# A change to a kernel

A Trainium2 kernel in raw Bass. Each change is traced through the code before it is run; then its result is given, and at the end why.

## The inputs

From the reference program:

~~~python
D_MODEL = 1024
BATCH = 1
SEQ = 256
DEPTH = 1
D_MIX = D_MODEL
RWKV_WIDTH = D_MIX // 2
RWKV_HEAD_DIM = 64
RWKV_HEADS = RWKV_WIDTH // RWKV_HEAD_DIM
DECAY_LORA = 64
ICLR_LORA = 64
GATE_LORA = 128
GLA_V_WIDTH = D_MIX - RWKV_WIDTH
GLA_HEADS = 4
GLA_DV = GLA_V_WIDTH // GLA_HEADS
GLA_DK = GLA_DV // 2
GLA_K_WIDTH = GLA_HEADS * GLA_DK
GLA_GATE_LORA = 16
GLA_TAU = 16.0
GLA_CHUNK = 16
N_GROUPS = 4
EXPERTS_PER_GROUP = 8
N_EXPERTS = N_GROUPS * EXPERTS_PER_GROUP
TOP_K = 2
D_EXPERT = 512
MOE_BLOCK = 128
RMS_EPS = 1e-6
RWKV_GN_EPS = 64e-5
RWKV_SPLITS = (RWKV_WIDTH, RWKV_WIDTH, RWKV_WIDTH, DECAY_LORA, DECAY_LORA, ICLR_LORA, ICLR_LORA, GATE_LORA)
GLA_SPLITS = (GLA_K_WIDTH, GLA_K_WIDTH, GLA_V_WIDTH, GLA_GATE_LORA, GLA_GATE_LORA, GLA_V_WIDTH)
RWKV_COLS = sum(RWKV_SPLITS)
D_IN_PROJ = RWKV_COLS + sum(GLA_SPLITS)
DEPTH_2 = 2
N_EVEN = (DEPTH_2 + 1) // 2
N_ODD = DEPTH_2 // 2
Q_BLOCK = 128
EPS = 1e-6
SB_HEADS = 8
SB_HEAD_DIM = 64
MLA_HEADS = 8
def setup_inputs(seed=0):
    out = dict(first_inputs(seed))
    for name, value in second_inputs(seed + 1).items():
        if name != "x":
            out[name + "_2"] = value
    return out
def setup_inputs(seed=0):
    import zlib
    import numpy as np
    out = dict(_drawn_inputs(seed))
    spreads = {}
    factors = {'rw_ln_b': 4.122,
     'moe_b_coarse': 3.5,
     'moe_b_fine': 3.016,
     'att_q_latent_norm_2': 5.425,
     'att_kv_latent_norm_2': 3.754,
     'att_q_norm_2': 3.385,
     'att_k_norm_2': 4.162,
     'ssm_norm_2': 42.958,
     'ssm_a_re_2': 200.0,
     'dffn_norm_2': 5.68,
     'moe_norm_2': 4.348,
     'ssm_a_im_2': 2.9,
     'ssm_log_dt_2': 2.913,
     'ssm_b_re_2': 2.863,
     'ssm_b_im_2': 3.255,
     'ssm_c_re_2': 2.995,
     'ssm_c_im_2': 2.827}
    for name, (base, spread) in spreads.items():
        noise = np.random.default_rng([zlib.crc32(name.encode()), seed]).standard_normal(out[name].shape)
        drawn = base * np.exp(spread * noise) if base else spread * noise
        out[name] = jnp.asarray(drawn.astype(out[name].dtype))
    for name, factor in factors.items():
        out[name] = (out[name] * factor).astype(out[name].dtype)
    return out
~~~

## The kernel

This version passes the check below. Parts that the changes do not touch are left out, as marked.

~~~python
from contextlib import ExitStack
import numpy as np
import concourse.bass as bass
from concourse import mybir
F32 = mybir.dt.float32
ALU = mybir.AluOpType
ACT = mybir.ActivationFunctionType
AXX = mybir.AxisListType.X
P = 128
T = 256
TT = T // P
D = 1024
KT = D // P
CH = 64
NCH = T // CH
# ... lines 16 to 20 left out
W = NH * HD
# ... lines 22 to 33 left out
N_E1, F1 = 32, 512
# ... lines 35 to 40 stand in the diff
                  ("ln2", 8), ("att", 8), ("qlat", 2), ("kvlat", 1), ("dffn", 8), ("ssm", 8), ("moe", 8),
# ... lines 42 to 44 left out
NPAR = _n
# ... lines 46 to 52 left out
def constants():
# ... lines 54 to 56 left out
    up = same & (r < c)
# ... lines 58 to 65 left out
    k["levf"] = np.concatenate(lev, 1)
    k["levb"] = np.concatenate([m.T for m in lev], 1)
# ... lines 68 to 73 stand in the diff
    k["eye2"] = (r % HD) == i[None, :HD]
    k["causal"] = np.where(c <= r, 0.0, -1e30)
# ... lines 76 to 88 left out
class Ring:
    def __init__(self, banks, filled, emptied, stages):
        self.banks, self.filled, self.emptied = banks, filled, emptied
        self.at, n = {}, 0
        for name, count in stages:
            self.at[name] = n
            n += count
        self.total = n
    def bank(self, n):
        return self.banks[n % 4]
    def claim(self, pe, n):
        if n >= 4:
            pe.wait_ge(self.emptied, n - 3)
        return self.banks[n % 4]
    def take(self, eng, n):
        eng.wait_ge(self.filled, n + 1)
        return self.banks[n % 4]
    def landed(self, eng, n):
        eng.wait_ge(self.emptied, n + 1)
class Own:
    def __init__(self, eng, sem):
        self.eng, self.sem, self.n = eng, sem, 0
    def __call__(self, ins):
        ins.then_inc(self.sem, 1)
        self.n += 1
        return self.n
    def settle(self):
        if self.n:
            self.eng.wait_ge(self.sem, self.n)
def block_kernel(nc, a, out):
    ctx = ExitStack()
    with ctx:
        def sb(name, shape, dt=F32, stack=None):
            return (stack or ctx).enter_context(nc.sbuf_tensor(name, shape, dt))
        def sem(name):
            return ctx.enter_context(nc.semaphore(name))
        par = sb("par", [P, NPAR])
        rows = sb("rows", [P, NROW])
        con = sb("con", [P, NCONST])
        x_sb = sb("x_sb", [P, TT, D])
        xn = sb("xn", [P, TT, D])
        hT = sb("hT", [P, KT, T])
        st = sb("st", [P, 96])
        slot = [sb(f"slot{i}", [P, KT, FC]) for i in range(3)]
        def pcol(name, i=0, n=1):
            o = PAR[name][0] + i
            return par[:, o:o + n]
# ... lines 136 to 138 left out
        def cst(name, i=0, n=None):
            o, m = C0[name]
            n = m if n is None else n
            return con[:, o + i * n:o + i * n + n]
        ident = cst("ident")
        psum = [ctx.enter_context(nc.psum_tensor(f"ps{i}", [P, 512], F32)) for i in range(8)]
# ... lines 145 to 170 left out
        a2 = sb("a2", [P, W], stack=rw)
# ... lines 172 to 188 left out
        X = sca[:, 0, :].rearrange("p (h c) -> p h c", h=NH)
# ... lines 190 to 195 left out
        S = sb("S", [P, NCH, 4, HD], stack=rw)
# ... lines 197 to 201 left out
        lat = sb("lat", [P, TT, 416], stack=att)
# ... lines 203 to 232 left out
        ffn = ExitStack()
        sg = sb("sg", [P, 2, T], stack=ffn)
        hact = sb("hact", [P, 2, 4, T], stack=ffn)
        wr = sb("wr", [P, KT, 48], stack=ffn)
        lg = sb("lg", [P, TT, 36], stack=ffn)
# ... lines 238 to 243 stand in the diff
        lora_in = sem("lora_in")
# ... lines 245 to 247 left out
        slot_in = [sem(f"slot_in{i}") for i in range(6)]
        v_filled, v_emptied = sem("v_filled"), sem("v_emptied")
        s_filled, s_emptied = sem("s_filled"), sem("s_emptied")
# ... lines 251 to 276 left out
        p_ready = sem("p_ready")
# ... lines 278 to 283 stand in the diff
        s5_h = sem("s5_h")
# ... lines 285 to 290 left out
        V = Ring(psum[0:4], v_filled, v_emptied, [
            ("ln1", 4), ("gl_z", 2)]
# ... lines 293 to 310 stand in the diff
            loads[name] = (i, uses[i])
# ... lines 312 to 314 left out
        moe1_use = list(uses)
# ... lines 316 to 321 left out
                use(f"f{u}_{j}", 3 * (u % 2) + j)
# ... lines 323 to 328 stand in the diff
            return slot[i]
        win = a["w_in"][0].rearrange("(t p) n -> p t n", p=P)
        ROOTS = ["ln1", "gla", "kk", "gn", "ln2", "lnf", "att", "lat", "heads", "dffn", "ssm", "moe"]
        NORMS = ["ln1", "ln2", "att", "dffn", "ssm", "moe"]
        block = ctx.enter_context(nc.Block())
# ... lines 334 to 341 stand in the diff
            sp.dma_start(par[:], a["par"]).then_inc(misc_in, 16)
            sp.dma_start(con[:], a["con"]).then_inc(misc_in, 16)
# ... lines 344 to 346 left out
            sp.dma_start(rows[:], a["rows"].partition_broadcast(P)).then_inc(misc_in, 16)
            sp.dma_start(gw2[:], a["gw2"]).then_inc(misc_in, 16)
# ... lines 349 to 352 left out
            sp.wait_ge(mixed, 1)
            sp.dma_start(w2[:], a["w2"]).then_inc(lora_in, 16)
            sp.dma_start(a2[:], a["a2"]).then_inc(lora_in, 16)
            sp.dma_start(g2[:], a["rw_g2"][0]).then_inc(lora_in, 16)
            load("r3", win[:, :, 1536:RW_COLS], V, V.at["rw_p"] + 1)
            wo = a["w_out"][0].rearrange("(t p) n -> p t n", p=P)
            load("o0", wo[:, :, 0:512], V, V.at["rw_p"] + 3)
            load("o1", wo[:, :, 512:1024], V, V.at["rw_p"] + 5)
# ... lines 361 to 375 stand in the diff
            unit(0, g1[0], u1[0], d1[0], None, None)
            unit(1, g1[1], u1[1], d1[1], None, None)
            with sp.Fori(1, N_E1 // 2) as i:
                for s in range(2):
                    e = 2 * i + s
# ... lines 381 to 424 stand in the diff
                    n = 2 * i + s
                    e, c = n // NFC, (n % NFC) * FC
# ... lines 427 to 433 stand in the diff
        @block.tensor
        def _(pe):
            def mm(o, l, r, start=True, stop=True):
                return nc.tensor.matmul(o, l, r, start=start, stop=stop)
# ... lines 438 to 446 left out
            def project_T(o, w, c, width=P):
                for k in range(KT):
                    last = mm(o, w[:, k, c:c + width], hT[:, k, :], k == 0, k == KT - 1)
                return last
# ... lines 451 to 468 left out
            project_T(S_.claim(pe, S_.at["gl_g"])[0:32, 0:T], w, 0, 32).then_inc(S_.filled, 1)
# ... lines 470 to 478 left out
            for d in range(DIRS):
# ... lines 480 to 507 left out
                for e in range(2):
                    b = V.claim(pe, V.at[f"gl{d}_y"] + e)
                    o = 64 * e
                    for t in range(TT):
                        for k in range(2):
                            h, q = 2 * k + e, (2 * t + k) * P
                            for c in range(2):
                                g = 2 * t + c
                                first = g == order[0]
# ... lines 517 to 693 left out
            def out_proj(names, n):
                for c, name in enumerate(names):
                    w = arrived(pe, name)
# ... lines 697 to 728 stand in the diff
            pe.wait_ge(router_in, 16)
            b = V.claim(pe, V.at["route1"])
# ... lines 731 to 737 stand in the diff
            for i in range(2):
# ... lines 739 to 745 left out
            for t in range(TT):
                project(S_.claim(pe, S_.at["sv"] + t)[:, :], w, t, 0, 512).then_inc(S_.filled, 1)
            w = arrived(pe, "a3")
            for t in range(TT):
                project(S_.claim(pe, S_.at["lat"] + t)[:, 0:416], w, t, 0, 416).then_inc(S_.filled, 1)
# ... lines 751 to 780 left out
            for h in range(NH):
# ... lines 782 to 790 left out
                mm(b[:, T:2 * T], cst("after"), lf[:, 1, :]).then_inc(V.filled, 1)
# ... lines 792 to 801 left out
            for h in range(NH):
# ... lines 803 to 813 left out
                nc.tensor.transpose(b[:, 2 * P:3 * P], za[:, 0, T + P:2 * T], ident).then_inc(S_.filled, 1)
# ... lines 815 to 827 left out
            turn(V.at["dffn"])
# ... lines 829 to 835 stand in the diff
            w = arrived(pe, "s0")
# ... lines 837 to 860 left out
            for t in range(TT):
                for c in range(2):
                    for r, ring in ((1, S_), (0, V)):
# ... lines 864 to 867 left out
                        last.then_inc(ring.filled, 1)
# ... lines 869 to 872 left out
            b = V.claim(pe, V.at["route2"])
# ... lines 874 to 880 stand in the diff
            def f(o, i, func, bias=0.0, scale=1.0, **k):
                return nc.scalar.activation(o, i, func, bias=bias, scale=scale, **k)
            def root(name, o, i):
                act.wait_ge(meansq, ROOTS.index(name) + 1)
# ... lines 885 to 898 left out
            for t in range(TT):
                b = S_.take(act, S_.at["gl_og"] + t)
                f(ogs[:, t, :], b[:, :], ACT.Silu).then_inc(S_.emptied, 1)
# ... lines 902 to 926 left out
            for d in range(DIRS):
# ... lines 928 to 944 left out
                for t in range(TT):
# ... lines 946 to 953 left out
# ... lines 954 to 973 stand in the diff
                empty(S_.at["sqk"] + j, (sqkT[:, 2 * j:2 * j + 2, :].rearrange("p a b -> p (a b)"), whole,
# ... lines 975 to 996 left out
            for h in range(NH):
# ... lines 998 to 1004 left out
                if h % 2:
# ... lines 1006 to 1012 stand in the diff
# ... lines 1013 to 1025 left out
            root("moe", st[:, 4:6], st[:, 2:4])
            act.wait_ge(logit_max, 2)
# ... lines 1028 to 1035 stand in the diff
            vec = nc.vector
            def tt(o, x, y, op):
                return vec.tensor_tensor(o, x, y, op)
            def ts(o, x, s1, op0, s2=None, op1=None):
                return vec.tensor_scalar(o, x, s1, s2, op0, op1) if op1 is not None else \
                    vec.tensor_scalar(o, x, s1, None, op0)
            def stt_(o, x, s, y, op0, op1):
                return vec.scalar_tensor_tensor(out=o, in0=x, scalar=s, in1=y, op0=op0, op1=op1)
            def do(ins):
                own(ins)
                own.settle()
            def signal(ins, s, value):
                ins.then_inc(s, 1)
                dve.wait_ge(s, value)
# ... lines 1050 to 1055 left out
            def rooted_(name):
                dve.wait_ge(rooted, ROOTS.index(name) + 1)
            def mean_square(name, i, o, n, eps):
                signal(ts(o, i, 1.0 / n, ALU.mult, eps, ALU.add), meansq, ROOTS.index(name) + 1)
            def norm(name, dst=None):
# ... lines 1061 to 1068 left out
                for t in range(TT):
                    ins = ts((dst or xn)[:, t, :], x_sb[:, t, :], st[:, 6 + t:7 + t], ALU.mult)
                    if t == 0 or dst is not None:
                        own(ins)
                if dst is None:
                    ins.then_inc(normed, 1)
# ... lines 1075 to 1360 left out
            do(ts(st[:, 18:20], st[:, 18:20], 1.0, ALU.add))
            do(tt(st[:, 18:20], st[:, 18:20], st[:, 12:14], ALU.mult))
# ... lines 1363 to 1387 stand in the diff
            turned(V.at["att"], "att")
            S_.landed(dve, S_.at["lat"] + 1)
# ... lines 1390 to 1404 left out
            for k in range(3):
                j = V.at["lat"] + k // 2
                b = V.take(dve, j)
                ins = ts(latT[:, k, :], b[:, (k % 2) * T:(k % 2) * T + T],
                         pcol("qlat", k) if k < 2 else pcol("kvlat"), ALU.mult)
                if k:
                    ins.then_inc(V.emptied, 1)
# ... lines 1412 to 1485 left out
            for h in range(NH):
# ... lines 1487 to 1491 left out
                tt(za[:, 1, T + P:2 * T], b[:, T + P:2 * T], cst("causal"), ALU.add).then_inc(V.emptied, 1)
# ... lines 1493 to 1501 left out
                signal(ts(za[:, 0, T:2 * T], za[:, 0, T:2 * T], st[:, 29:30], ALU.mult), p_ready, h + 1)
            add_out(V.at["wout2"])
# ... lines 1504 to 1511 stand in the diff
# ... lines 1512 to 1586 left out
            for j in range(16):
# ... lines 1588 to 1591 left out
                v0, v1 = vst[:, 0, :], vst[:, 1, :]
# ... lines 1593 to 1631 left out
            vec.tensor_copy(lm[:, :, 0:8], b[:, 0:16].rearrange("p (t c) -> p t c", t=TT)).then_inc(V.emptied, 1)
# ... lines 1633 to 1638 left out
            do(ts(st[:, 18:20], st[:, 18:20], 1.0, ALU.add))
# ... lines 1640 to 1652 stand in the diff
        "ssm_w_glu_2", "moe_router_2", "moe_w_gate_2", "moe_w_up_2", "moe_w_down_2"]
def layout(x):
    col = lambda v: v.reshape(-1, P).T
    f = np.float32
    par = [x["ln1_w"], x["rw_mu"], x["rw_w0_f"], x["rw_w0_b"], x["rw_a0_f"], x["rw_a0_b"], x["rw_k_k"],
# ... lines 1658 to 1667 left out
    for r, (b, c) in enumerate((("ssm_b_re_2", "ssm_c_re_2"), ("ssm_b_im_2", "ssm_c_im_2"))):
        bb = x[b][0].reshape(4, 4, 2, 64, 16)
        cc = x[c][0].reshape(16, 2, 16, 64)
# ... lines 1671 to 1698 left out
~~~

## The check

Each version is built for the chip and then run in the instruction-level simulator with its race detector on. The run must end, and the outputs must be finite and agree with the reference within bounds. A version can fail by a data race, a semaphore race, a deadlock, NaN or inf, wrong values, a read of memory that it has not written, or a refusal by the build. The simulator fills memory that was never written with NaN and refuses most reads of bytes that still belong to an earlier tile. The race detector takes semaphore waits and drains, with what follows from them, as order. Queue order serves between TensorE's matmuls and transposes, except in the row-tile case below; on another engine it does not order a compute instruction's write after an earlier compute instruction's read, whatever the distance. It also counts as data races, when nothing orders them, two engines on one PSUM bank and 32-partition quadrant, reads included; two matmuls from different row tiles of one tiling mode into one bank and quadrant; and two Pool instructions in which different Q7 cores both read or both write the same 16 partitions, the cores being counted from each operand's start partition. A wait on an engine's compute instruction covers its earlier compute instructions. Most reads of SBUF or PSUM bytes last written under another tensor's name are refused, padding included.

## Change 1, to the kernel above

~~~diff
--- before.py
+++ after.py
@@ -35,6 +35,7 @@
 N_E2, F2 = 8, 3584
 FC = 512
 NFC = F2 // FC
+CAP = P
 PAR = {}
 _n = 0
 for _name, _c in (("ln1", 8), ("mu", 15), ("w0", 8), ("a0", 8), ("k_k", 4), ("k_a", 4), ("r_k", 4), ("gb", 4),
@@ -68,6 +69,7 @@
     k["headones"] = (r // HD) == (c // HD)
     t = np.arange(T)
     k["reset"] = np.concatenate([np.tile(t % CH != 0, (P, 1)), np.tile(t % CH != CH - 1, (P, 1))], 1)
+    k["iota"] = np.tile(np.arange(CAP), (P, 1))
     k["before"] = r < c
     k["after"] = r > c
     k["ones"] = np.ones((P, P))
@@ -238,6 +240,17 @@
         lm = sb("lm", [P, TT, 32], stack=ffn)
         top = sb("top", [P, TT, 8], stack=ffn)
         wexp = sb("wexp", [P, TT, N_E1], stack=ffn)
+        msk = sb("msk", [P, TT, N_E1], stack=ffn)
+        rank = sb("rank", [P, TT, N_E1], stack=ffn)
+        cnt = sb("cnt", [P, 2], stack=ffn)
+        over = sb("over", [P, 1], mybir.dt.int32, stack=ffn)
+        sel = sb("sel", [P, 2, TT, CAP], stack=ffn)
+        selT = sb("selT", [CAP, T], stack=ffn)
+        xgT = sb("xgT", [P, 2, KT, CAP], stack=ffn)
+        sgx = sb("sgx", [CAP, FC], stack=ffn)
+        hsb = sb("hsb", [CAP, FC], stack=ffn)
+        hTs = sb("hTs", [P, 4, CAP], stack=ffn)
+        yacc = sb("yacc", [CAP, D], stack=ffn)
         ffn.close()
         misc_in = sem("misc_in")
         x_in = sem("x_in")
@@ -278,6 +291,10 @@
         logit_max = sem("logit_max")
         logit_exp = sem("logit_exp")
         silu_done = sem("silu_done")
+        ranked = sem("ranked")
+        route_known = sem("route_known")
+        gu_read = sem("gu_read")
+        down_read = sem("down_read")
         s5_arg = sem("s5_arg")
         s5_val = sem("s5_val")
         s5_mat = sem("s5_mat")
@@ -293,18 +310,53 @@
             + [(f"gl{d}_{n}", c) for d in range(DIRS) for n, c in (("q", 2), ("h", 2), ("y", 2))]
             + [("rw_p", 8), ("kk", 2)]
             + [(f"rw{d}_{n}", c) for d in range(DIRS) for n, c in (("t0", inv_items), ("t1", inv_items), ("s", 2), ("y", 2))]
-            + [("bonus", 1), ("gate", 2), ("mixT", 4), ("wout", 4), ("ln2", 4), ("route1", 1), ("moe1", 4 * N_E1),
+            + [("bonus", 1), ("gate", 2), ("mixT", 4), ("wout", 4), ("ln2", 4), ("route1", 1), ("rank1", 1),
                ("att", 4), ("lat", 2), ("q_up", 4), ("kv_up", 4), ("stick", 16), ("mla", 8), ("wout2", 4),
                ("dffn", 4), ("ffn", 4 * NFC), ("ssm", 4), ("u", 2), ("s5", 32), ("glu", 4),
-               ("moe", 4), ("route2", 1), ("moe2", 4 * N_E2 * NFC)])
+               ("moe", 4), ("route2", 1), ("rank2", 1)])
         S_ = Ring(psum[4:8], s_filled, s_emptied, [
             ("gl_qk", 2), ("gl_v", 2), ("gl_g", 1), ("gl_og", 2), ("gl0_kt", 1), ("gl1_kt", 1),
             ("vt", 2)]
             + [(f"rw{d}_{n}", c) for d in range(DIRS) for n, c in (("lora", 4), ("t0", 8), ("t1", 8))]
-            + [("moe1", 4 * N_E1), ("sqk", 4), ("sv", 2), ("lat", 2), ("headsT", 8)]
+            + [("sqk", 4), ("sv", 2), ("lat", 2), ("headsT", 8)]
             + [(f"st{h}", 1) for h in range(HP)]
             + [(f"ml{h}", c) for h in range(HP) for c in (3,)]
-            + [("ffn", 4 * NFC), ("glu", 4), ("moe2", 4 * N_E2 * NFC)])
+            + [("ffn", 4 * NFC), ("glu", 4)])
+        class Experts:
+            def __init__(self, name, count, nfc, done, used, last_s):
+                self.name, self.count, self.nfc, self.done, self.used, self.last_s = \
+                    name, count, nfc, done, used, last_s
+                self.hid_filled, self.hid_emptied = sem(name + "_hid_filled"), sem(name + "_hid_emptied")
+                self.out_filled, self.out_emptied = sem(name + "_out_filled"), sem(name + "_out_emptied")
+                self.dense_silu = sem(name + "_dense_silu")
+                self.x_filled, self.x_emptied = sem(name + "_x_filled"), sem(name + "_x_emptied")
+                self.y_filled, self.y_emptied = sem(name + "_y_filled"), sem(name + "_y_emptied")
+                self.z_filled, self.z_emptied = sem(name + "_z_filled"), sem(name + "_z_emptied")
+                self.silu, self.sel_ready = sem(name + "_silu"), sem(name + "_sel_ready")
+                full = self.items(False, False)
+                self.len = len(full)
+                self.first_len = self.len - 1
+                self.back = {n: i - self.len for i, n in enumerate(full)}
+            def items(self, first, last):
+                out = []
+                for c in range(self.nfc):
+                    out += [f"gate{c}"] + [f"hT{c}"] * (not (first and c == 0)) + [f"up{c}"]
+                    if c == self.nfc - 1 and not last:
+                        out += ["ga", "gb"]
+                    if c == min(1, self.nfc - 1):
+                        out += ["selT"]
+                return out
+            def walk(self, eng, expert):
+                expert(0, 0, 2, True, False)
+                base = 2 + self.first_len
+                with eng.Fori(0, self.count // 2 - 1) as i:
+                    expert(i, 1, base + 2 * self.len * i, False, False)
+                    expert(i, 2, base + 2 * self.len * i + self.len, False, False)
+                i = self.count // 2 - 1
+                expert(i, 1, base + 2 * self.len * i, False, True)
+                return base + 2 * self.len * i + self.len - 2
+            def phase(self, k, first):
+                return 2 if first else (2 + self.first_len + (self.len if k == 2 else 0)) % 4
         loads, uses = {}, [0] * 6
         def use(name, i):
             uses[i] += 1
@@ -323,6 +375,15 @@
         for n, i in (("s0", 3), ("s1", 4), ("s2", 5)):
             use(n, i)
         moe2_use = list(uses)
+        moe1 = Experts("moe1", N_E1, 1, 0, moe1_use, S_.at["rw1_t1"] + 7)
+        moe2 = Experts("moe2", N_E2, NFC, N_E1 + NFC, moe2_use, S_.at["glu"] + 3)
+        def either(eng, x, dense, gathered):
+            eng.wait_ge(route_known, 1 if x is moe1 else 2)
+            flag = eng.value_load(over[0:1, 0:1], min_val=0, max_val=1)
+            with eng.If(flag > 0):
+                dense(x)
+            with eng.Else():
+                gathered(x)
         def arrived(eng, name):
             i, n = loads[name]
             eng.wait_ge(slot_in[i], 16 * n)
@@ -334,8 +395,10 @@
         @block.sync
         def _(sp):
             def load(name, src, ring=None, item=None):
-                if ring is not None:
+                if isinstance(ring, Ring):
                     sp.wait_ge(ring.filled, item + 1)
+                elif ring is not None:
+                    sp.wait_ge(ring, item)
                 i, n = loads[name]
                 sp.dma_start(slot[i][:, 0:src.shape[1], 0:src.shape[2]], src).then_inc(slot_in[i], 16)
             sp.dma_start(x_sb[:], a["x"][0].rearrange("(t p) d -> p t d", p=P)).then_inc(x_in, 16)
@@ -361,15 +424,14 @@
             def unit(parity, gate, up, down, vwait, swait):
                 s = 3 * parity
                 if vwait is not None:
-                    sp.wait_ge(v_filled, vwait)
+                    sp.wait_ge(gu_read, vwait)
                 sp.dma_start(slot[s][:], gate.rearrange("(t p) n -> p t n", p=P)).then_inc(slot_in[s], 16)
                 sp.dma_start(slot[s + 1][:], up.rearrange("(t p) n -> p t n", p=P)).then_inc(slot_in[s + 1], 16)
                 if swait is not None:
-                    sp.wait_ge(s_filled, swait)
+                    sp.wait_ge(down_read, swait)
                 sp.dma_start(slot[s + 2][:].rearrange("p a b -> p (a b)").rearrange("p (t n) -> p t n", t=4),
                              down.rearrange("(t p) n -> p t n", p=P)).then_inc(slot_in[s + 2], 16)
             g1, u1, d1 = a["moe_w_gate"][0], a["moe_w_up"][0], a["moe_w_down"][0]
-            v1, s1 = V.at["moe1"], S_.at["moe1"]
             sp.wait_ge(mixed, 2)
             sp.wait_ge(v_filled, V.at["wout"] + 4)
             sp.dma_start(wr[:, :, 0:36], a["wr1"].rearrange("(t p) n -> p t n", p=P)).then_inc(router_in, 16)
@@ -381,44 +443,45 @@
                     unit(s, g1[bass.ds(e, 1), :, :].rearrange("o k n -> (o k) n"),
                          u1[bass.ds(e, 1), :, :].rearrange("o k n -> (o k) n"),
                          d1[bass.ds(e, 1), :, :].rearrange("o k n -> (o k) n"),
-                         v1 + 8 * i + 4 * s - 4, s1 + 8 * i + 4 * s - 4)
+                         2 * i + s - 1, 2 * i + s - 1)
             aw = a["att_w_in_2"][0].rearrange("(t p) n -> p t n", p=P)
-            load("a0", aw[:, :, 0:512], V, v1 + 4 * N_E1 - 5)
+            load("a0", aw[:, :, 0:512], gu_read, N_E1 - 1)
             load("a1", aw[:, :, 512:1024])
-            load("a2", aw[:, :, 1024:1536], S_, s1 + 4 * N_E1 - 5)
-            load("a3", aw[:, :, 1536:1952], V, v1 + 4 * N_E1 - 1)
+            load("a2", aw[:, :, 1024:1536], down_read, N_E1 - 1)
+            load("a3", aw[:, :, 1536:1952], gu_read, N_E1)
             ow = a["att_w_out_2"][0].rearrange("(t p) n -> p t n", p=P)
             load("p0", ow[:, :, 0:512])
-            load("p1", ow[:, :, 512:1024], S_, s1 + 4 * N_E1 - 1)
+            load("p1", ow[:, :, 512:1024], down_read, N_E1)
             sp.wait_ge(mixed, 3)
             sp.dma_start(wq_up[:], a["att_w_q_up_2"][0].rearrange("(t p) n -> p t n", p=P)).then_inc(up_in, 16)
             sp.dma_start(wkv_up[:], a["att_w_kv_up_2"][0]).then_inc(up_in, 16)
             fg, fu, fd = a["dffn_w_gate_2"][0], a["dffn_w_up_2"][0], a["dffn_w_down_2"][0]
-            vf, sf = V.at["ffn"], S_.at["ffn"]
             for u in range(NFC):
                 c = slice(u * FC, u * FC + FC)
                 if u == 0:
                     vw, sw = None, None
                     sp.wait_ge(s_filled, S_.at["sv"] + 2)
                 elif u == 1:
-                    vw, sw = V.at["wout2"] + 4, None
+                    vw, sw = None, None
+                    sp.wait_ge(v_filled, V.at["wout2"] + 4)
                 else:
-                    vw, sw = vf + 4 * (u - 1), sf + 4 * (u - 1)
+                    vw, sw = N_E1 + u - 1, N_E1 + u - 1
                 unit(u % 2, fg[:, c], fu[:, c], fd[c, :], vw, sw)
             sp.wait_ge(mixed, 4)
             sp.dma_start(bT[:], a["bT"]).then_inc(ssm_in, 16)
             sp.dma_start(cT[:], a["cT"]).then_inc(ssm_in, 16)
-            load("s0", a["ssm_w_in_2"][0].rearrange("(t p) n -> p t n", p=P), V, vf + 4 * (NFC - 1) - 1)
+            load("s0", a["ssm_w_in_2"][0].rearrange("(t p) n -> p t n", p=P), gu_read, N_E1 + NFC - 1)
             glu = a["ssm_w_glu_2"][0].rearrange("(t p) n -> p t n", p=P)
             for n, k in (("s1", 0), ("s2", 1)):
                 i, _ = loads[n]
-                sp.wait_ge(s_filled, sf + 4 * (NFC - 1))
+                sp.wait_ge(down_read, N_E1 + NFC - 1)
                 sp.dma_start(slot[i][:].rearrange("p a b -> p (a b)").rearrange("p (t n) -> p t n", t=4),
                              glu[:, :, k * D:k * D + D]).then_inc(slot_in[i], 16)
             g2_, u2_, d2_ = a["moe_w_gate_2"][0], a["moe_w_up_2"][0], a["moe_w_down_2"][0]
-            v2, s2 = V.at["moe2"], S_.at["moe2"]
-            unit(0, g2_[0][:, 0:FC], u2_[0][:, 0:FC], d2_[0][0:FC, :], vf + 4 * NFC, sf + 4 * NFC)
-            unit(1, g2_[0][:, FC:2 * FC], u2_[0][:, FC:2 * FC], d2_[0][FC:2 * FC, :], V.at["glu"] + 4, S_.at["glu"] + 4)
+            unit(0, g2_[0][:, 0:FC], u2_[0][:, 0:FC], d2_[0][0:FC, :], N_E1 + NFC, N_E1 + NFC)
+            sp.wait_ge(v_emptied, V.at["glu"] + 4)
+            sp.wait_ge(s_filled, S_.at["glu"] + 4)
+            unit(1, g2_[0][:, FC:2 * FC], u2_[0][:, FC:2 * FC], d2_[0][FC:2 * FC, :], None, None)
             sp.dma_start(wr[:, :, 0:8], a["moe_router_2"][0].rearrange("(t p) n -> p t n", p=P)).then_inc(router_in, 16)
             with sp.Fori(1, N_E2 * NFC // 2) as i:
                 for s in range(2):
@@ -427,7 +490,7 @@
                     unit(s, g2_[bass.ds(e, 1), :, bass.ds(c, FC)].rearrange("o k n -> (o k) n"),
                          u2_[bass.ds(e, 1), :, bass.ds(c, FC)].rearrange("o k n -> (o k) n"),
                          d2_[bass.ds(e, 1), bass.ds(c, FC), :].rearrange("o k n -> (o k) n"),
-                         v2 + 8 * i + 4 * s - 4, s2 + 8 * i + 4 * s - 4)
+                         N_E1 + NFC + n - 1, N_E1 + NFC + n - 1)
             sp.wait_ge(out_ready, 1)
             sp.dma_start(out[0].rearrange("(t p) d -> p t d", p=P), x_sb[:]).then_inc(out_done, 16)
             sp.wait_ge(out_done, 16)
@@ -697,32 +760,139 @@
                     for t in range(TT):
                         project(V.claim(pe, n + 2 * c + t)[:, :], w, t, 0, 512).then_inc(V.filled, 1)
             out_proj(("o0", "o1"), V.at["wout"])
-            def expert(parity, loaded, name, vn, sn):
+            def expert(parity, loaded, hid, out_, vn, sn):
+                vf, ve, vp = hid
+                sf, se, sp_ = out_
                 gate, up, down = slot[3 * parity:3 * parity + 3]
                 down = down[:].rearrange("p a b -> p (a b)").rearrange("p (t n) -> p t n", t=4)
                 pe.wait_ge(slot_in[3 * parity], 16 * loaded[0])
                 pe.wait_ge(slot_in[3 * parity + 1], 16 * loaded[1])
                 for f in range(4):
-                    pe.wait_ge(V.emptied, vn + f - 3)
-                    b = V.bank(V.at[name] + f)
+                    pe.wait_ge(ve, vn + f - 3)
+                    b = V.bank(vp + f)
                     project_T(b[:, 0:T], gate, f * P)
-                    project_T(b[:, T:2 * T], up, f * P).then_inc(V.filled, 1)
+                    project_T(b[:, T:2 * T], up, f * P).then_inc(vf, 1)
                 pe.wait_ge(slot_in[3 * parity + 2], 16 * loaded[2])
-                pe.wait_ge(V.emptied, vn + 4)
+                pe.wait_ge(ve, vn + 4)
                 for t in range(TT):
                     for c in range(2):
-                        pe.wait_ge(S_.emptied, sn + 2 * t + c - 3)
-                        b = S_.bank(S_.at[name] + 2 * t + c)
+                        pe.wait_ge(se, sn + 2 * t + c - 3)
+                        b = S_.bank(sp_ + 2 * t + c)
                         for f in range(4):
                             last = mm(b[:, :], hact[:, parity, f, t * P:t * P + P],
                                       down[:, f, c * 512:c * 512 + 512], f == 0, f == 3)
-                        last.then_inc(S_.filled, 1)
-            def experts(units, used, name):
-                vn, sn = V.at[name], S_.at[name]
-                with pe.Fori(0, units // 2) as i:
+                        last.then_inc(sf, 1)
+            def dense(x):
+                with pe.Fori(0, x.count * x.nfc // 2) as i:
                     for s in range(2):
-                        k = [used[3 * s + j] + i + 1 for j in range(3)]
-                        expert(s, k, name, vn + 8 * i + 4 * s, sn + 8 * i + 4 * s)
+                        k = [x.used[3 * s + j] + i + 1 for j in range(3)]
+                        expert(s, k, (x.hid_filled, x.hid_emptied, 0), (x.out_filled, x.out_emptied, 0),
+                               8 * i + 4 * s + 4, 8 * i + 4 * s + 4)
+            def gathered(x):
+                def gather(n, b, bank):
+                    for j in range(2):
+                        if n is not None:
+                            pe.wait_ge(x.x_emptied, n + j - 3)
+                        o = psum[(bank + j) % 4]
+                        for k in range(4):
+                            c = (4 * j + k) * P
+                            for t in range(TT):
+                                last = mm(o[:, k * CAP:k * CAP + CAP], xn[:, t, c:c + P], sel[:, b, t, :],
+                                          t == 0, t == 1)
+                        last.then_inc(x.x_filled, 1)
+                def turn_hidden(n, bank, up_item):
+                    pe.wait_ge(x.x_emptied, up_item + 1)
+                    o = psum[bank % 4]
+                    for f in range(4):
+                        last = nc.tensor.transpose(o[:, f * CAP:f * CAP + CAP], hsb[:, f * P:f * P + P], ident)
+                    last.then_inc(x.x_filled, 1)
+                def down_proj(n, c, parity, arrived_, before):
+                    w = slot[3 * parity + 2][:].rearrange("p a b -> p (a b)").rearrange("p (t n) -> p t n", t=4)
+                    pe.wait_ge(slot_in[3 * parity + 2], 16 * arrived_)
+                    pe.wait_ge(x.x_emptied, n + 1)
+                    if c == 0 and before is not None:
+                        pe.wait_ge(x.y_emptied, 2 * before + 2)
+                    for h in range(2):
+                        for f in range(4):
+                            last = mm(psum[4 + h][:, :], hTs[:, f, :], w[:, f, h * 512:h * 512 + 512],
+                                      c == 0 and f == 0, c == x.nfc - 1 and f == 3)
+                        if c == x.nfc - 1:
+                            last.then_inc(x.y_filled, 1)
+                def scatter(e):
+                    pe.wait_ge(x.y_emptied, 2 * e + 4)
+                    for j in range(4):
+                        pe.wait_ge(x.z_emptied, 4 * e + j + 1)
+                        t, c = j // 2, j % 2
+                        mm(psum[6 + j % 2][:, :], selT[:, t * P:t * P + P],
+                           yacc[:, c * 512:c * 512 + 512]).then_inc(x.z_filled, 1)
+                def used(i, k, c, j):
+                    u = k * x.nfc + c
+                    return x.used[3 * (u % 2) + j] + x.nfc * i + u // 2 + 1
+                def one(i, k, base, first, last):
+                    at = {n: j for j, n in enumerate(x.items(first, last))}
+                    ph = x.phase(k, first)
+                    b = k % 2
+                    e = 2 * i + k
+                    for c in range(x.nfc):
+                        par = (k * x.nfc + c) % 2
+                        n = base + at[f"gate{c}"]
+                        if c == 0:
+                            pe.wait_ge(x.x_emptied, 2 if first else base + x.back["gb"] + 1)
+                        pe.wait_ge(x.x_emptied, n - 3) if not (first and c == 0) else None
+                        pe.wait_ge(slot_in[3 * par], 16 * used(i, k, c, 0))
+                        for q in range(KT):
+                            r = mm(psum[(ph + at[f"gate{c}"]) % 4][:, :], xgT[:, b, q, :], slot[3 * par][:, q, :],
+                                   q == 0, q == KT - 1)
+                        r.then_inc(x.x_filled, 1)
+                        if f"hT{c}" in at:
+                            n = base + at[f"hT{c}"]
+                            pe.wait_ge(x.x_emptied, n - 3)
+                            turn_hidden(n, ph + at[f"hT{c}"],
+                                        base + (at[f"up{c - 1}"] if c else x.back[f"up{x.nfc - 1}"]))
+                        n = base + at[f"up{c}"]
+                        if not (first and c == 0):
+                            pe.wait_ge(x.x_emptied, n - 3)
+                        pe.wait_ge(slot_in[3 * par + 1], 16 * used(i, k, c, 1))
+                        for q in range(KT):
+                            r = mm(psum[(ph + at[f"up{c}"]) % 4][:, :], xgT[:, b, q, :], slot[3 * par + 1][:, q, :],
+                                   q == 0, q == KT - 1)
+                        r.then_inc(x.x_filled, 1)
+                        if f"hT{c}" in at:
+                            ki, cc = (k, c - 1) if c else (k - 1, x.nfc - 1)
+                            down_proj(base + at[f"hT{c}"], cc, 1 - par,
+                                      used(i, ki, cc, 2), (e if c else e - 1) if not first else None)
+                        if c == x.nfc - 1 and not last:
+                            pe.wait_ge(x.sel_ready, e + 2)
+                            gather(base + at["ga"], 1 - b, ph + at["ga"])
+                        if c == min(1, x.nfc - 1):
+                            if not first:
+                                scatter(e - 1)
+                            pe.wait_ge(x.x_emptied, base + at["selT"] - 3)
+                            o = psum[(ph + at["selT"]) % 4]
+                            for t in range(TT):
+                                r = nc.tensor.transpose(o[:, t * P:t * P + P], sel[:, b, t, :], ident)
+                            r.then_inc(x.x_filled, 1)
+                pe.wait_ge(x.sel_ready, 1)
+                gather(None, 0, 0)
+                n = x.walk(pe, one)
+                pe.wait_ge(x.x_emptied, n - 3)
+                up_item = n - len(x.items(False, True)) + x.items(False, True).index(f"up{x.nfc - 1}")
+                turn_hidden(n, x.phase(1, False) + len(x.items(False, True)), up_item)
+                i = x.count // 2 - 1
+                down_proj(n, x.nfc - 1, (x.nfc + x.nfc - 1) % 2, used(i, 1, x.nfc - 1, 2), x.count - 1)
+                scatter(x.count - 1)
+            def experts(x, rank_item):
+                pe.wait_ge(ranked, 1 if x is moe1 else 2)
+                b = V.claim(pe, rank_item)
+                n = x.count
+                mm(b[:, 0:n], cst("before"), msk[:, 0, 0:n])
+                mm(b[:, n:2 * n], cst("before"), msk[:, 1, 0:n], True, False)
+                mm(b[:, n:2 * n], cst("ones"), msk[:, 0, 0:n], False, True)
+                mm(b[:, 2 * n:3 * n], cst("ones"), msk[:, 0, 0:n], True, False)
+                mm(b[:, 2 * n:3 * n], cst("ones"), msk[:, 1, 0:n], False, True).then_inc(V.filled, 1)
+                V.landed(pe, rank_item)
+                S_.landed(pe, x.last_s)
+                either(pe, x, dense, gathered)
             pe.wait_ge(normed, 2)
             turn(V.at["ln2"])
             V.landed(pe, V.at["ln2"] + 3)
@@ -731,7 +901,7 @@
             for t in range(TT):
                 last = project(b[:, t * 36:t * 36 + 36], wr, t, 0, 36)
             last.then_inc(V.filled, 1)
-            experts(N_E1, moe1_use, "moe1")
+            experts(moe1, V.at["rank1"])
             pe.wait_ge(normed, 3)
             turn(V.at["att"])
             V.landed(pe, V.at["att"] + 3)
@@ -829,7 +999,8 @@
             V.landed(pe, V.at["dffn"] + 3)
             for u in range(NFC):
                 k = [loads[f"f{u}_{j}"][1] for j in range(3)]
-                expert(u % 2, k, "ffn", V.at["ffn"] + 4 * u, S_.at["ffn"] + 4 * u)
+                expert(u % 2, k, (V.filled, V.emptied, V.at["ffn"]), (S_.filled, S_.emptied, S_.at["ffn"]),
+                       V.at["ffn"] + 4 * u, S_.at["ffn"] + 4 * u)
             pe.wait_ge(normed, 5)
             turn(V.at["ssm"])
             V.landed(pe, V.at["ssm"] + 3)
@@ -874,7 +1045,7 @@
             for t in range(TT):
                 last = project(b[:, t * 8:t * 8 + 8], wr, t, 0, 8)
             last.then_inc(V.filled, 1)
-            experts(N_E2 * NFC, moe2_use, "moe2")
+            experts(moe2, V.at["rank2"])
         @block.scalar
         def _(act):
             own = Own(act, act_own)
@@ -954,20 +1125,33 @@
                     for c in range(2):
                         empty(s + 6 + c, (Hc[:, 2 * t + c].rearrange("p a b -> p (a b)"), lambda b: b[:, 0:256], 1.0))
             root("gn", st[:, 64:80], st[:, 48:64])
-            def gates(base, n):
+            def gates(phase, n, credit, filled, emptied, done):
                 for h in range(4):
-                    act.wait_ge(V.filled, n + h + 1)
-                    act.wait_ge(V.emptied, n + h - 1)
-                    b = V.bank(base + h)
-                    f(sg[:, h % 2, :], b[:, 0:T], ACT.Silu).then_inc(silu_done, 1)
+                    act.wait_ge(filled, n + h + 1)
+                    act.wait_ge(emptied, n + h - 1 + credit)
+                    b = V.bank(phase + h)
+                    f(sg[:, h % 2, :], b[:, 0:T], ACT.Silu).then_inc(done, 1)
+            def dense(x):
+                with act.Fori(0, x.count * x.nfc) as i:
+                    gates(0, 4 * i, 4, x.hid_filled, x.hid_emptied, x.dense_silu)
+            def gathered(x):
+                def one(i, k, base, first, last):
+                    at = {n: j for j, n in enumerate(x.items(first, last))}
+                    ph = x.phase(k, first)
+                    for c in range(x.nfc):
+                        act.wait_ge(x.x_filled, base + at[f"gate{c}"] + 1)
+                        if not (first and c == 0):
+                            up = at[f"up{c - 1}"] if c else x.back[f"up{x.nfc - 1}"]
+                            act.wait_ge(x.x_emptied, base + up + 1)
+                        f(sgx[:, :], psum[(ph + at[f"gate{c}"]) % 4][:, :], ACT.Silu).then_inc(x.silu, 1)
+                x.walk(act, one)
             root("ln2", st[:, 4:6], st[:, 2:4])
             act.wait_ge(logit_max, 1)
             for t in range(TT):
                 f(lg[:, t, 0:4], lg[:, t, 0:4], ACT.Exp, bias=st[:, 10 + t:11 + t], accum_out=st[:, 12 + t:13 + t])
                 f(wexp[:, t, :], lm[:, t, :], ACT.Exp, bias=st[:, 14 + t:15 + t])
                 f(st[:, 18 + t:19 + t], top[:, t, 1:2], ACT.Exp, bias=st[:, 14 + t:15 + t]).then_inc(logit_exp, 1)
-            with act.Fori(0, N_E1) as i:
-                gates(V.at["moe1"], V.at["moe1"] + 4 * i)
+            either(act, moe1, dense, gathered)
             root("lnf", st[:, 4:6], st[:, 2:4])
             root("att", st[:, 4:6], st[:, 2:4])
             for j in range(4):
@@ -1006,7 +1190,7 @@
                     empty(s + 2, (hT[:, 4 + h // 2, :], lambda b: b[:, 0:T], 1.0))
             root("dffn", st[:, 4:6], st[:, 2:4])
             for u in range(NFC):
-                gates(V.at["ffn"], V.at["ffn"] + 4 * u)
+                gates(V.at["ffn"], V.at["ffn"] + 4 * u, 0, V.filled, V.emptied, silu_done)
             root("ssm", st[:, 4:6], st[:, 2:4])
             p16 = lambda i: par16[:, i, :]
             f(p16(0), pcol("ldt", 0, 16), ACT.Exp).then_inc(s5_val, 1)
@@ -1028,8 +1212,7 @@
             for t in range(TT):
                 f(wexp[:, t, 0:8], lm[:, t, 0:8], ACT.Exp, bias=st[:, 14 + t:15 + t])
                 f(st[:, 18 + t:19 + t], top[:, t, 1:2], ACT.Exp, bias=st[:, 14 + t:15 + t]).then_inc(logit_exp, 1)
-            with act.Fori(0, N_E2 * NFC) as i:
-                gates(V.at["moe2"], V.at["moe2"] + 4 * i)
+            either(act, moe2, dense, gathered)
         @block.vector
         def _(dve):
             own = Own(dve, dve_own)
@@ -1363,25 +1546,117 @@
             do(vec.reciprocal(st[:, 20:22], st[:, 18:20]))
             for t in range(TT):
                 top_two(0, 32, t, True)
-            def unit(base, sbase, n, sn, silus, parity, weight):
+            def unit(hid, out_, n, sn, credit, silus, parity, weight):
+                vf, ve, vp, done = hid
+                sf, se, sp_ = out_
                 for f in range(4):
-                    dve.wait_ge(V.filled, n + f + 1)
-                    dve.wait_ge(silu_done, silus + f + 1)
-                    b = V.bank(base + f)
-                    tt(hact[:, parity, f, :], b[:, T:2 * T], sg[:, f % 2, :], ALU.mult).then_inc(V.emptied, 1)
-                dve.wait_ge(S_.emptied, sn)
+                    dve.wait_ge(vf, n + f + 1)
+                    dve.wait_ge(done, silus + f + 1)
+                    b = V.bank(vp + f)
+                    tt(hact[:, parity, f, :], b[:, T:2 * T], sg[:, f % 2, :], ALU.mult).then_inc(ve, 1)
+                dve.sem_inc(gu_read, 1)
+                dve.wait_ge(se, sn + credit)
                 for t in range(TT):
                     for c in range(2):
-                        dve.wait_ge(S_.filled, sn + 2 * t + c + 1)
-                        b = S_.bank(sbase + 2 * t + c)
+                        dve.wait_ge(sf, sn + 2 * t + c + 1)
+                        b = S_.bank(sp_ + 2 * t + c)
                         o = x_sb[:, t, c * 512:c * 512 + 512]
-                        stt_(o, b[:, :], weight(t), o, ALU.mult, ALU.add).then_inc(S_.emptied, 1)
-            with dve.Fori(0, N_E1 // 2) as i:
-                for s in range(2):
-                    e = 2 * i + s
-                    unit(V.at["moe1"], S_.at["moe1"], V.at["moe1"] + 4 * e, S_.at["moe1"] + 4 * e, 4 * e, s,
-                         lambda t: wexp[:, t, bass.ds(e, 1)])
-            dve.wait_ge(S_.emptied, S_.at["moe1"] + 4 * N_E1)
+                        stt_(o, b[:, :], weight(t), o, ALU.mult, ALU.add).then_inc(se, 1)
+                dve.sem_inc(down_read, 1)
+            def dense(x):
+                dve.sem_inc(x.hid_emptied, 4)
+                dve.sem_inc(x.out_emptied, 4)
+                with dve.Fori(0, x.count * x.nfc // 2) as i:
+                    for s in range(2):
+                        u = 2 * i + s
+                        e = u // x.nfc if x.nfc > 1 else u
+                        unit((x.hid_filled, x.hid_emptied, 0, x.dense_silu), (x.out_filled, x.out_emptied, 0),
+                             4 * u, 4 * u, 4, 4 * u, s, lambda t: wexp[:, t, bass.ds(e, 1)])
+                dve.wait_ge(x.out_emptied, 4 + 4 * x.count * x.nfc)
+            def gathered(x):
+                gain = "ln2" if x is moe1 else "moe"
+                def choose(e, b):
+                    for t in range(TT):
+                        ins = ts(sel[:, b, t, :], cst("iota"), rank[:, t, bass.ds(e, 1)], ALU.is_equal)
+                    ins.then_inc(x.sel_ready, 1)
+                def take(n):
+                    dve.wait_ge(x.x_filled, n + 1)
+                def places(n, bank, b):
+                    for j in range(2):
+                        take(n + j)
+                        for k in range(4):
+                            c = 4 * j + k
+                            ins = ts(xgT[:, b, c, :], psum[(bank + j) % 4][:, k * CAP:k * CAP + CAP], pcol(gain, c),
+                                     ALU.mult)
+                        ins.then_inc(x.x_emptied, 1)
+                def outputs(e):
+                    for h in range(2):
+                        dve.wait_ge(x.y_filled, 2 * e + h + 1)
+                        vec.tensor_copy(yacc[:, h * 512:h * 512 + 512], psum[4 + h][:, :]).then_inc(x.y_emptied, 1)
+                    dve.sem_inc(down_read, min(2, x.nfc))
+                def add(e):
+                    dve.wait_ge(x.z_emptied, 4 * e + 2)
+                    for j in range(4):
+                        t, c = j // 2, j % 2
+                        dve.wait_ge(x.z_filled, 4 * e + j + 1)
+                        o = x_sb[:, t, c * 512:c * 512 + 512]
+                        stt_(o, psum[6 + j % 2][:, :], wexp[:, t, bass.ds(e, 1)], o, ALU.mult,
+                             ALU.add).then_inc(x.z_emptied, 1)
+                def one(i, k, base, first, last):
+                    at = {n: j for j, n in enumerate(x.items(first, last))}
+                    ph = x.phase(k, first)
+                    b = k % 2
+                    e = 2 * i + k
+                    if not last:
+                        choose(e + 1, 1 - b)
+                    for c in range(x.nfc):
+                        dve.wait_ge(x.silu, x.nfc * e + c + 1)
+                        dve.sem_inc(x.x_emptied, 1)
+                        if f"hT{c}" in at:
+                            take(base + at[f"hT{c}"])
+                            vec.tensor_copy(hTs[:, :, :].rearrange("p a b -> p (a b)"),
+                                            psum[(ph + at[f"hT{c}"]) % 4][:, :]).then_inc(x.x_emptied, 1)
+                            if c >= 2:
+                                dve.sem_inc(down_read, 1)
+                        take(base + at[f"up{c}"])
+                        tt(hsb[:, :], psum[(ph + at[f"up{c}"]) % 4][:, :], sgx[:, :], ALU.mult).then_inc(x.x_emptied, 1)
+                        dve.sem_inc(gu_read, 1)
+                        if c == 0 and not first:
+                            outputs(e - 1)
+                        if c == x.nfc - 1 and not last:
+                            places(base + at["ga"], ph + at["ga"], 1 - b)
+                        if c == min(1, x.nfc - 1):
+                            if not first:
+                                add(e - 1)
+                            take(base + at["selT"])
+                            vec.tensor_copy(selT[:, :], psum[(ph + at["selT"]) % 4][:, 0:T]).then_inc(x.x_emptied, 1)
+                dve.sem_inc(x.y_emptied, 2)
+                dve.sem_inc(x.z_emptied, 2)
+                choose(0, 0)
+                places(0, 0, 0)
+                n = x.walk(dve, one)
+                take(n)
+                vec.tensor_copy(hTs[:, :, :].rearrange("p a b -> p (a b)"),
+                                psum[(x.phase(1, False) + len(x.items(False, True))) % 4][:, :]).then_inc(x.x_emptied, 1)
+                outputs(x.count - 1)
+                add(x.count - 1)
+                dve.wait_ge(x.z_emptied, 4 * x.count + 2)
+            def ranks(k, x, item):
+                n = x.count
+                own.settle()
+                for t in range(TT):
+                    do(ts(msk[:, t, 0:n], lm[:, t, 0:n], top[:, t, 1:2], ALU.is_ge))
+                signal(vec.memset(st[:, 92:93], 0.0), ranked, k)
+                b = V.take(dve, item)
+                own(vec.tensor_reduce(cnt[:, 0:1], b[:, 2 * n:3 * n], AXX, ALU.max))
+                stt_(rank[:, :, 0:n], b[:, 0:2 * n].rearrange("p (t e) -> p t e", t=TT), 1.0, msk[:, :, 0:n],
+                     ALU.add, ALU.mult).then_inc(V.emptied, 1)
+                V.landed(dve, item)
+                own.settle()
+                do(ts(rank[:, :, 0:n], rank[:, :, 0:n], -1.0, ALU.add))
+                signal(ts(over[:, :], cnt[:, 0:1], CAP + 0.5, ALU.is_ge), route_known, k)
+            ranks(1, moe1, V.at["rank1"])
+            either(dve, moe1, dense, gathered)
             norm("lnf", x_sb)
             signal(tt(x_sb[:, :, :], x_sb[:, :, :], tiled(row("lnf"), TT), ALU.mult), mixed, 3)
             norm("att")
@@ -1504,8 +1779,8 @@
             norm("dffn")
             turned(V.at["dffn"], "dffn")
             for u in range(NFC):
-                unit(V.at["ffn"], S_.at["ffn"], V.at["ffn"] + 4 * u, S_.at["ffn"] + 4 * u, 4 * (N_E1 + u), u % 2,
-                     lambda t: 1.0)
+                unit((V.filled, V.emptied, V.at["ffn"], silu_done), (S_.filled, S_.emptied, S_.at["ffn"]),
+                     V.at["ffn"] + 4 * u, S_.at["ffn"] + 4 * u, 0, 4 * u, u % 2, lambda t: 1.0)
             dve.wait_ge(S_.emptied, S_.at["ffn"] + 4 * NFC)
             signal(vec.memset(st[:, 92:93], 0.0), mixed, 4)
             norm("ssm")
@@ -1640,13 +1915,8 @@
             do(vec.reciprocal(st[:, 20:22], st[:, 18:20]))
             for t in range(TT):
                 top_two(0, 8, t, True)
-            with dve.Fori(0, N_E2 * NFC // 2) as i:
-                for s in range(2):
-                    u = 2 * i + s
-                    e = u // NFC
-                    unit(V.at["moe2"], S_.at["moe2"], V.at["moe2"] + 4 * u, S_.at["moe2"] + 4 * u,
-                         4 * (N_E1 + NFC) + 4 * u, s, lambda t: wexp[:, t, bass.ds(e, 1)])
-            dve.wait_ge(S_.emptied, S_.at["moe2"] + 4 * N_E2 * NFC)
+            ranks(2, moe2, V.at["rank2"])
+            either(dve, moe2, dense, gathered)
             vec.memset(st[:, 92:93], 0.0).then_inc(out_ready, 1)
 _RAW = ["x", "w_in", "rw_g2", "w_out", "moe_w_gate", "moe_w_up", "moe_w_down", "att_w_in_2", "att_w_q_up_2",
         "att_w_kv_up_2", "att_w_out_2", "dffn_w_gate_2", "dffn_w_up_2", "dffn_w_down_2", "ssm_w_in_2",
~~~

### Trace

1. The diff, in order.
 - `CAP = P`; an `iota` constant of 128 columns.
 - `ffn` gains `msk`, `rank`, `cnt`, `over`, `sel`, `selT`, `xgT`, `sgx`, `hsb`, `hTs`, `yacc`.
 - Semaphores `ranked`, `route_known`, `gu_read`, `down_read`, and 13 per `Experts`.
 - The V and S_ rings lose the moe stages; V gains `rank1` and `rank2`.
 - `either` branches on `over`.
 - SP waits move to `gu_read`/`down_read`.
 - PE, ACT and DVE each get `dense` and `gathered`; `unit`, `expert` and `gates` gain parameters; DVE gets `ranks`.

2. Space. The new `ffn` rows come to 256+256+8+4+2048+1024+8192+2048+2048+2048+4096 = 22028 bytes, plus 512 in `con`. `ffn` is a closed overlay, and its base is left out, so no total can be formed.

3. Ring arithmetic. S_ loses multiples of 4, so its banks stay. V moves by one after `route1`; every printed use goes through `V.at` and `% 4`. `last_s` for moe1 is `rw1_t1 + 7`, the S_ item before `sqk`. `V.landed(pe, rank_item)` and `S_.landed(pe, x.last_s)` empty all eight banks before either branch.

4. Ranking. `before[k,m] = k<m` gives an exclusive prefix, and tile 1 adds `ones` times tile 0. The groups in the bank run one after another, so each start clears bits only after the previous group has finished. `(rank+1)*msk-1` yields -1 for unselected tokens. `cnt` and `rank` are settled by `V.landed` and `own.settle()` before `do(ts(rank...))` and the `over` write. Threshold 128.5 gives int 0 or 1, and every branching engine waits on `route_known` first. `top`, and `lm` for moe1, come from left-out lines.

5. Does the credit of 4 in `dense` line up? PE at u=0 waits `hid_emptied` >= 1..4, met by `sem_inc(…,4)`, then 8 after four products. ACT waits 4u+h-1+4, so `sg[h%2]` is free after h-2. DVE waits `out_emptied` >= 4u+4. The end needs 4+4·count·nfc, exactly what arrives. In ffn the credit is 0 and `silu_done` now starts at 0, matching `4 * u`, since moe1 uses `dense_silu`.

6. `walk`, nfc=1. First items: gate 2, up 3, ga 4, gb 5, selT 6. Then base is 7 with gate 7, hT 8, up 9, ga 10, gb 11, selT 12; the next base is 13. Phases 2, 3, 1 equal 2, 7, 13 mod 4. The last expert is e=31, base 7+12·15=187, items 187..190, final hT 191. The return value is 187+6-2=191, and the bank is (3+4)%4=3=191%4. For nfc=7 the full length is 24 and base 25, phase 1 throughout.

7. Can DVE's `sem_inc(x.x_emptied, 1)` overtake a pending `then_inc` and release a wait early? Base 7: the gate waits for 6 (gb), so silu and the gate credit can come while the selT copy (item 6) is unfinished. Count 7 is then ambiguous. hT waits 5 and 4, up waits 6, `down_proj` waits 9, which needs selT, gate and hT all counted. ga's wait for 7 and gb's for 8 come after that 9. For nfc=7, selT is counted at base+7 and may be passed by gate2; gate3 waits base+7, but `down_proj` has already waited base+9. The ambiguous value never decides anything. ACT's wait on the earlier up is below these values.

8. Operand reuse. `sgx`: ACT waits for the previous up emptied. `hsb`: DVE takes hT c before writing up c, so the transposes have read it; PE waits up+1 before reading. `hTs`: hT c+1 is issued after down c-1, and the Trainium skill's page TensorE: Matmul & The Clock Gate has matmuls completing in order, so its fill covers that read. `sel[1-b]` is rewritten after selT of e-1 was taken; `xgT[1-b]` after the previous gates and ups were filled. `xn` is read unscaled and multiplied by `pcol(gain, c)`, as the transposed activations need.

9. Outputs. `y_emptied` starts at 2. At nfc=1 the down projection of expert e-1 waits 2e, meaning `outputs(e-2)`; at nfc=7 that of expert e waits 2e+2, meaning `outputs(e-1)`. `scatter(e)` waits 2e+4 for yacc. Scatter item j waits 4e+j+1, which frees its bank among 6 and 7; at e=0, j=2 this is 3, one add after the two credits. `add` waits 4e+2 before updating `x_sb` again, and the end waits 4·count+2. `yacc` is overwritten only after `add` took all four scatters. selT copy e follows scatter e-1 by PE order. Banks 4 and 5 stay untouched between chunks of an accumulation.

10. Weight slots. Unit n needs unit n-2 read: SP waits n-1. `gu_read` rises after `take(up)`. `down_read`: nfc=1 adds 1 per `outputs`; nfc=7 adds five at hT2..hT6 plus 2 in `outputs`, seven. At hT c, down c-2 is complete. These are sequencer increments, which do not stand for DVE completion, but the freed bytes are read by PE, whose fill DVE has waited on. Totals are 32, then 39 after ffn; `s0` waits 38, unit 5, and moe2 unit 0 waits 39. `used` gives `nfc*i + u//2 + 1`, equal to global unit //2 + 1.

11. Is there a cycle? nfc=7, next expert c=0: its down load waits for old chunk 5, released by `outputs` after up0. Gate and up were loaded ahead of that wait; down 6 of the old expert was loaded after hT6 released chunk 4. DVE order (silu, hT, up, outputs, places, add, selT) matches PE order (gate, hT, up, down, gather, scatter, selT). `sel_ready` e+2 is met by `choose(e+1)` at the head of the expert. The order closes.

12. Legality. No Pool instruction touches PSUM; all writes there are matmuls or fp32 transposes. Each output is at most 512 columns. `rank[:, t, bass.ds(e,1)]` is a per-partition scalar. Writes to `sel`, `selT`, `xgT`, `hsb`, `hTs` and `yacc` cover every byte read.

13. Weighed: no certain fault shows. The riskiest access is the PSUM reuse guarded by the mixed `x_emptied` count, closed by `pe.wait_ge(x.x_emptied, n + 1)` in `down_proj`. What remains is unprinted space and aliasing. The forecast is a pass.

Verdict before the run: it passes the check (chance of passing: 78 in 100).

### Result

The version passed the check.

## Why change 1 passed

A near version failed with a data race:

~~~text
RaceCondition: Single-core race (core 0)
READ(slot2) without proper synchronization with prior op WRITE(slot2) that updates slot_in2 to 80, but this READ only waited on slot_in2 >= 64. The prior op is SDMA packets on HWDGE queue of SP (qSPDynamicHW) engines 0,1,2,3,4,5,6,7,8,9,10,11,12,13,14,15 (#27 on engine 0).
[cut]
~~~

From that version to this one (the hunks that bear on the fault; 5 others are left out):

~~~diff
--- before.py
+++ after.py
@@ -1595,7 +1594,7 @@
                         dve.wait_ge(x.y_filled, 2 * e + h + 1)
                         vec.tensor_copy(yacc[:, h * 512:h * 512 + 512], psum[4 + h][:, :]).then_inc(x.y_emptied, 1)
-                def add(e, skip):
-                    if not skip:
-                        dve.wait_ge(x.z_emptied, 4 * e)
+                    dve.sem_inc(down_read, min(2, x.nfc))
+                def add(e):
+                    dve.wait_ge(x.z_emptied, 4 * e + 2)
                     for j in range(4):
                         t, c = j // 2, j % 2
@@ -1618,5 +1617,5 @@
                             vec.tensor_copy(hTs[:, :, :].rearrange("p a b -> p (a b)"),
                                             psum[(ph + at[f"hT{c}"]) % 4][:, :]).then_inc(x.x_emptied, 1)
-                            if not (first and c == 1):
+                            if c >= 2:
                                 dve.sem_inc(down_read, 1)
                         take(base + at[f"up{c}"])
@@ -1638,9 +1639,7 @@
                 vec.tensor_copy(hTs[:, :, :].rearrange("p a b -> p (a b)"),
                                 psum[(x.phase(1, False) + len(x.items(False, True))) % 4][:, :]).then_inc(x.x_emptied, 1)
-                dve.sem_inc(down_read, 1)
                 outputs(x.count - 1)
-                dve.sem_inc(down_read, 1)
-                add(x.count - 1, False)
-                dve.wait_ge(x.z_emptied, 4 * x.count)
+                add(x.count - 1)
+                dve.wait_ge(x.z_emptied, 4 * x.count + 2)
             def ranks(k, x, item):
                 n = x.count
~~~

Slot 2 and slot 5 hold the down weights, and SP reloads one once `down_read` reaches n-1. So `down_read` may count a unit only after its down matmuls have ended.

In moe1 (`nfc` 1), `hT0` of expert e transposes the hidden values of e-1, and `down_proj` for e-1 comes later. This version counts that unit in `outputs`, after both `y_filled` waits: `dve.sem_inc(down_read, min(2, x.nfc))`. `if c >= 2` removes the count at `hT0`. With `nfc` 7, hT2 to hT6 add 5 and `outputs` adds 2.

The near version counted at every hT under `if not (first and c == 1)`. With `nfc` 1 that skips nothing: at `hT0` of expert 1, `down_read` became 1 before unit 0's down matmuls were known to have run. SP's wait of 1 for unit 2 then passed. With `nfc` 7 its own increments were sound, though in the printed lines moe1 adds 33 for 32 units, and that surplus stays in the shared counter.

The message fits: a read of `slot2` waited for `slot_in2` 64 while a write carrying it to 80 was already placed. The pair is likely unit 0's down read and unit 2's load; no expert is named. The printed waits on `z_emptied` grow by 2 and do not bear on this. The deciding rule is the code's own count against the read it stands for; the message confirms it.

On a chip. No chip run of this version is shown, and a pass in the simulator leaves that open.

The trace in hindsight. The forecast was right. Step 10 decided it: `down_read` adds 1 per `outputs` at `nfc` 1, and five plus 2 at `nfc` 7, with "At hT c, down c-2 is complete". At `nfc` 1 the near version's count ran one unit ahead of that relation at `hT0`. Step 6 is false in "phase 1 throughout": the first expert has phase 2, and phase 1 holds from base 25 on. Its banks still match the items. Step 2's space total and step 4's `top`, and `lm` for moe1, rested on left-out lines; the build and run settle both for this version. The log does not say which branch ran, so the other branch of each `either` is not shown as run.

To carry over. When a reload wait moves to a hand-kept counter in a loop that defers a matmul to the next trip, check at each increment, for every trip length used, that a fill from the last reader of that slot, or from a later compute instruction of its engine, has already been waited for.
